# A change to a kernel

A Trainium2 kernel in raw Bass. Each change is traced through the code before it is run; then its result is given, and at the end why.

## The inputs

From the reference program:

~~~python
D_MODEL = 1024
BATCH = 1
SEQ = 256
DEPTH = 4
DEC_BATCH = 8
DEC_SEQ = 8
PAST_LEN = 1024
PAGE_SIZE = 128
N_MIXERS = 4
NL_CONV = (DEPTH + 3) // 4
NL_SWA = (DEPTH + 2) // 4
NL_POOL = (DEPTH + 1) // 4
NL_MLA = DEPTH // 4
D_FF = 4 * D_MODEL
CONV_WIDTH = 3
SWA_GROUPS = ((128, 1), (512, 4), (2048, 16))
N_SWA_GROUPS = 3
SWA_HEADS = 8
SWA_HEAD_DIM = 64
SWA_WIDTH = SWA_HEADS * SWA_HEAD_DIM
SWA_BLK = 128
SWA_SCALE = SWA_HEAD_DIM ** -0.5
POOL_WINDOWS = (2, 4, 8, 16)
POOL_GROUP = D_MODEL // 4
POOL_HIST = 15
MLA_HEADS = 8
Q_LORA = 384
KV_LORA = 256
QK_NOPE = 128
QK_ROPE = 64
V_DIM = 128
MLA_BLK = 128
MLA_SCALE = (QK_NOPE + QK_ROPE) ** -0.5
ROPE_BASE = 10000.0
EPS = 1e-6
NEG = -1e30
kernel_name = 'hybrid_conv_dilswa_pool_mla_adaln_step'
~~~

The reference program's inputs, by name, type and shape:

~~~text
x_prompt: float32 [1, 256, 1024]
x_sample: float32 [8, 8, 1024]
state_conv: float32 [1, 8, 2, 1024]
state_swa0: float32 [1, 8, 128, 2, 8, 64]
state_swa1: float32 [1, 8, 512, 2, 8, 64]
state_swa2: float32 [1, 8, 1024, 2, 8, 64]
state_pool: float32 [1, 8, 15, 1024]
cache_mla: float32 [1, 80, 128, 320]
page_table: int32 [8, 8]
c_prompt: float32 [1, 1024]
c_sample: float32 [8, 1024]
ada_w: float32 [4, 1024, 6144]
ada_b: float32 [4, 6144]
norm1_g: float32 [4, 1024]
norm2_g: float32 [4, 1024]
mlp_w1: float32 [4, 1024, 4096]
mlp_w2: float32 [4, 4096, 1024]
conv_w_in: float32 [1, 1024, 3072]
conv_k: float32 [1, 3, 1024]
conv_w_out: float32 [1, 1024, 1024]
swa_w_qkv: float32 [1, 1024, 4608]
swa_qn_g: float32 [1, 3, 64]
swa_kn_g: float32 [1, 3, 64]
swa_w_o: float32 [1, 512, 1024]
pool_w: float32 [1, 4, 256, 256]
pool_scale: float32 [1, 1024]
mla_w_qa: float32 [1, 1024, 384]
mla_g_qa: float32 [1, 384]
mla_w_qb: float32 [1, 384, 1536]
mla_w_kva: float32 [1, 1024, 320]
mla_g_kva: float32 [1, 256]
mla_w_kvb: float32 [1, 256, 2048]
mla_g_qn: float32 [1, 128]
mla_g_kn: float32 [1, 128]
mla_g_qr: float32 [1, 64]
mla_g_kr: float32 [1, 64]
mla_w_o: float32 [1, 1024, 1024]
~~~

## The kernel

This version passes the check below. Parts that the changes do not touch are left out, as marked.

~~~python
from contextlib import ExitStack
import numpy as np
import concourse.bass as bass
from concourse import mybir
F32 = mybir.dt.float32
F32R = mybir.dt.float32r
I32 = mybir.dt.int32
ALU = mybir.AluOpType
ACT = mybir.ActivationFunctionType
AX_X = mybir.AxisListType.X
P = 128
D = 1024
KD = D // P
TP = 256
NS, SS = 8, 8
TS = NS * SS
T = TP + TS
DEPTH = 4
PAST = 1024
EPS = 1e-6
NEG = -1e30
SWA = ((128, 1), (512, 4), (2048, 16))
G = 3
H = 8
SWA_HD = 64
SWA_W = H * SWA_HD
SWA_SCALE = SWA_HD ** -0.5
SWA_KEEP = [min(w, PAST) for w, _ in SWA]
OLD_BLOCKS = 9
S_BLOCKS = OLD_BLOCKS + G
PAGE, PAGES, N_PHYS = 128, PAST // 128, 80
LORA, ROPE, NOPE, VD, QL = 256, 64, 128, 128, 384
LAT = LORA + ROPE
# ... lines 34 to 38 left out
NCH = {"ada": [0] * 96}
for _l, _m in enumerate(({"conv_in": [2] * 12, "conv_out": [2] * 4},
# ... lines 41 to 46 left out
    if _l == 3:
        _out, _m1, _m2 = NCH.pop("mla_out"), NCH.pop("mlp1_3"), NCH.pop("mlp2_3")
# ... lines 49 to 73 left out
def tables():
# ... lines 75 to 106 left out
    half = ROPE // 2
# ... lines 108 to 120 left out
class Steps:
    def __init__(self, eng, sem):
        self.eng, self.sem, self.base, self.k = eng, sem, 0, 0
    def mark(self, ins):
        ins.then_inc(self.sem, 1)
        self.k += 1
    def link(self, ins):
        self.mark(ins)
        self.eng.wait_ge(self.sem, self.base + self.k)
    def enter(self, i, per):
        self.base0, self.per = self.base + self.k, per
# ... lines 132 to 135 left out
def build(nc, A, O):
    with ExitStack() as ctx:
        def sb(name, shape, dt=F32):
# ... lines 139 to 144 left out
        def sem(name):
            if name not in sems:
                sems[name] = ctx.enter_context(nc.semaphore(name))
            return sems[name]
# ... lines 149 to 167 left out
        def area(*shape, at=None):
            n = int(np.prod(shape))
            a = taken[0] if at is None else at
            if at is None:
                taken[0] += n
            assert a + n <= WORK, (a, n)
            names = "abcd"[:len(shape)]
            return work[:, a:a + n].rearrange(f"p ({' '.join(names)}) -> p {' '.join(names)}",
                                              **dict(zip(names, shape)))
        x_in, vec_in, c_in = area(3, D), area(3, P), area(D)
        cv_in, cv_b, cv_c, cv_v = area(D), area(KD, T), area(KD, T), area(KD, T)
        cv_p = area(KD, 2 + TP)
        cv_s = area(KD, NS, 2 + SS)
        cv_st, cv_out = area(KD, 2 + 2 * NS), area(D, at=WORK - D)
        ada_rows = area(2, D, at=20000)
        HIDDEN = 4 * KD * T
        hidden = area(4 * KD, T, at=0)
# ... lines 185 to 190 left out
        sw_q = area(12, T)
        sw_kt = area(2, SWA_W)
        sw_k, sw_v = area(12, T), area(3, G * SWA_W)
        both = taken[0]
        sw_sq, sw_s, sw_pT, sw_m = area(4, T), area(2, G * TP), area(2, 6, P), area(2, 4)
        taken[0] = both
        sd_q = area(12, NS, 2, SS)
# ... lines 198 to 203 stand in the diff
        pl_a, pl_b = area(2, HIST + TP), area(2, HIST + TP)
        pl_sa, pl_sb = area(2, NS, HIST + SS), area(2, NS, HIST + SS)
        pl_d, pl_out = area(KD, T), area(2, D)
        pl_in = area(D, at=2 * HIDDEN)
        taken[0] = 0
        ml_kvb = area(2, H, NOPE + VD, at=WORK - 4096)
        ml_qn, ml_wkT, ml_qp = area(H, T), area(H, LORA), area(H, T)
        ml_lat, ml_rope, ml_tok, ml_qa = area(2, T), area(T), area(3, LAT), area(3, T)
        ml_sq, ml_rot = area(4, T), area(2, T)
        both = taken[0]
        ml_V, ml_k, ml_s = area(2, H, VD), area(H, TP), area(2, TP)
        ml_pT, ml_m = area(2, 2, P), area(2, 4)
        taken[0] = both
        md_q, md_qr = area(2, NS, H, SS), area(NS, H, SS)
        md_pg = [area(PAGES, LAT), area(PAGES, LAT, at=0)]
# ... lines 219 to 225 stand in the diff
        def tb(name, rows=P):
            return tab[0:rows, TAB[name]]
        ident, ones, halves = tb("ident"), tb("ones"), tb("halves")
        def vcol(row, parts=P):
# ... lines 230 to 235 stand in the diff
        VEC_DMAS = 16
        stores = [0]
        def store(eng, dst, src):
            eng.dma_start(dst, src).then_inc(sem("stored"), 16)
            stores[0] += 1
# ... lines 241 to 262 left out
        def _(sp):
# ... lines 264 to 303 left out
            def windows(n, kv, dst, done):
                def old(g):
                    return A[f"state_swa{g}"][0, bass.ds(n, 1)][:, :, kv]
                sp.dma_start(dst[:, 0, :], old(0).rearrange("n p h d -> (n p) (h d)")).then_inc(done, 16)
                sp.dma_start(dst[:, 1:5, :], old(1).rearrange("n (b p) h d -> (n p) b (h d)", p=P)).then_inc(done, 16)
                last = old(2).rearrange("n (b j r) h d -> (n b) j r (h d)", j=16, r=16)
                for b in range(4):
                    sp.dma_start(dst[:, 5 + b, :], last[b, :, 0:8, :]).then_inc(done, 16)
            windows(0, 0, sd_K[0], sem("swa_K_landed0"))
            windows(1, 0, sd_K[1], sem("swa_K_landed1"))
            windows(0, 1, sd_V, sem("swa_V_landed"))
            with sp.Fori(0, NS // 2 - 1) as i:
                for half in range(2):
                    n = 2 * i + half
                    sp.wait_ge(sem("swd_keys_turned"), 12 * n + 12)
                    windows(n + 2, 0, sd_K[half], sem(f"swa_K_landed{half}"))
                    sp.wait_ge(sem("swd_pv"), n + 1)
                    windows(n + 1, 1, sd_V, sem("swa_V_landed"))
            sp.wait_ge(sem("swd_pv"), NS - 1)
            windows(NS - 1, 1, sd_V, sem("swa_V_landed"))
# ... lines 324 to 333 left out
            def pages(n, half):
                for j in range(PAGES):
                    phys = sp.value_load(pages_sb[0:1, bass.ds(n * PAGES + j, 1)], min_val=0, max_val=N_PHYS - 1)
                    sp.dma_start(md_pg[half][:, j, :], A["cache_mla"][0, bass.ds(phys, 1)].rearrange("a p e -> (a p) e"))\
                      .then_inc(sem(f"pages_landed{half}"), 16)
            pages(0, 0)
            pages(1, 1)
            with sp.Fori(1, NS // 2) as i:
                for half in range(2):
                    sp.wait_ge(sem("md_pv"), 2 * i + half - 1)
# ... lines 344 to 356 left out
        def _(gp):
# ... lines 358 to 383 left out
            for i, (g, t) in enumerate(KEY_TILES):
                gp.wait_ge(sem("key_tile_copied"), i + 1)
                if t < 2:
                    r0 = t * P if g else 0
                    dst, rows = O[f"swa{g}_p"][0, 0, r0:r0 + P, 0].rearrange("p h d -> p (h d)"), P
                else:
                    r0 = O[f"swa{g}_s"].shape[2] - SS
                    dst, rows = O[f"swa{g}_s"][0, :, r0:r0 + SS, 0].rearrange("n s h d -> n s (h d)"), TS
                gp.dma_start(dst, sw_kt[0:rows, i % 2, :]).then_inc(sem(f"key_tile_stored{i % 2}"), 16)
# ... lines 393 to 396 left out
            gp.dma_start(O["mla_p"].rearrange("a b (t p) e -> p (a b t) e", p=P), ml_tok[:, 0:2, :]).then_inc(sem("latent_rows_stored"), 16)
            gp.dma_start(O["mla_s"].rearrange("a n s e -> (a n s) e"), ml_tok[0:TS, 2, :]).then_inc(sem("latent_rows_stored"), 16)
# ... lines 399 to 408 left out
        def _(act):
# ... lines 410 to 421 left out
            def vec_rows(row, n, src, col=0):
                act.dma_start(vec_in[row - 256:row - 256 + n, 2, col:col + src.shape[-1]], src).then_inc(vecs, 16)
# ... lines 424 to 459 left out
            def copy_chunk(phase, u, c, dst, m=P, n=T):
                a = chunk_no(phase, u, c)
                wait_chunk(act, phase, u, c)
                act.activation(dst, bank[a % 4][0:m, 0:n], ACT.Copy).then_inc(acc_free[a % 4], 1)
            def rms(name, phase, chunks, items, sq, n=T):
# ... lines 465 to 472 left out
                for i, (u, c, m, dst) in enumerate(chunks):
# ... lines 474 to 481 left out
                    act.activation(dst, bank[a % 4][0:m, 0:n], ACT.Copy).then_inc(acc_free[a % 4], 1)
                for i in range(roots, len(items)):
                    root(i)
            def prompt_attention(name, s, pT, m, scale, blocks):
                for j in range(17):
                    if j < 16:
                        act.wait_ge(sem(f"{name}_max"), j + 1)
                        w = blocks(j % 2) * P
                        act.activation(s[:, j % 2, 0:w], s[:, j % 2, 0:w], ACT.Exp, bias=m[:, j % 2, 1:2],
                                       scale=scale, accum_out=m[:, j % 2, 2:3]).then_inc(sem(f"{name}_exp"), 1)
                    if j >= 1:
                        i = j - 1
                        act.wait_ge(sem(f"{name}_turned"), i + 1)
                        if i >= 2:
                            act.wait_ge(sem(f"{name}_pv"), i - 1)
# ... lines 497 to 502 left out
            def decode_exp(name, n, s, p, scale):
                act.wait_ge(sem(f"{name}_sub"), n + 1)
                act.activation(p, s, ACT.Exp, scale=scale).then_inc(sem(f"{name}_exp"), 1)
# ... lines 506 to 591 left out
            for t in range(3):
                rows = P if t < 2 else TS
                act.wait_ge(sem("latent_turned"), t + 1)
                act.activation(ml_tok[0:rows, t, :], bank[4 + t % 2][0:rows, 0:LAT], ACT.Copy).then_inc(sem("latent_tok"), 1)
# ... lines 596 to 603 left out
            for h in range(H):
                act.wait_ge(sem("wk_turned"), h + 1)
                act.activation(ml_wkT[:, h, :], bank[6 + h % 2][:, 0:LORA], ACT.Copy).then_inc(sem("wk_copied"), 1)
            prompt_attention("mlp", ml_s, ml_pT, ml_m, MLA_SCALE, lambda b: b + 1)
            def page_squares(k, first=False, j=0):
                act.wait_ge(sem("md_keys"), k + 2 if not first else 1)
# ... lines 610 to 614 left out
            def mla_pages(n, between=None):
                for j in range(PAGES + 1):
                    if j < PAGES:
                        act.wait_ge(sem("md_turned"), PAGES * n + j + 1)
# ... lines 619 to 624 left out
                act.wait_ge(sem("md_reduced"), PAGES * n + PAGES + 1)
# ... lines 626 to 644 left out
        def _(pe):
# ... lines 646 to 649 left out
            def turn(dst, src, m):
                return pe.transpose(dst, src, ident[0:m, 0:m])
            def unit(phase, u, kc, cols, chunks, rhs, n=T):
# ... lines 653 to 655 left out
                for c, (col, m, ks) in enumerate(chunks):
# ... lines 657 to 661 left out
                    mm.then_inc(sem("unit_done" if c == len(chunks) - 1 else "early_chunk_done"), 1)
# ... lines 663 to 687 left out
            def mlp(l):
# ... lines 689 to 706 left out
                with pe.Fori(0, 4) as i:
                    for u in range(4):
                        for c in range(2):
                            a = a1 + 2 * u + c
                            pe.wait_ge(acc_free[a % 4], a // 4 + 2 * i)
                            products(a, b1 + u, u, c, lambda k: h_hi[:, k, :], lambda k: h_lo[:, k, :], i,
                                     ready=h_ready if u == c == 0 else None)\
# ... lines 714 to 813 left out
            def prompt_attention(name, s, pT, blocks, scores, values):
                for j in range(18):
# ... lines 816 to 819 left out
                    if 1 <= j <= 16:
                        i = j - 1
                        pe.wait_ge(sem(f"{name}_normed"), i + 1)
# ... lines 823 to 827 left out
                    if j >= 2:
                        i = j - 2
                        pe.wait_ge(sem(f"{name}_pT"), i + 1)
                        values(i // 2, i % 2, i % 2).then_inc(sem(f"{name}_pv"), 1)
            def swa_scores(hd, b):
                o = 64 * (hd % 2)
                n = (b + 1) * P
                for g in range(G):
                    j = 4 * g + hd // 2
                    dst = bank[2 * b + (g // 2 if b else 0)]
                    col = (g % 2) * n if b else g * n
# ... lines 839 to 841 left out
            def swa_values(hd, b, buf):
# ... lines 843 to 846 left out
                for x in range(nb):
                    g, t = x // (b + 1), x % (b + 1)
                    v = sw_v[:, t, g * SWA_W + hd * 64:g * SWA_W + (hd + 1) * 64]
# ... lines 850 to 852 left out
            prompt_attention("swp", sw_s, sw_pT, lambda b: G * (b + 1), swa_scores, swa_values)
            pe.wait_ge(sem("swa_prompt_done"), 1)
            def swa_turn_and_score(n, half):
                for c in range(5):
                    if c < 4:
                        for i, (b0, nb) in enumerate(((0, 4), (4, 4), (8, 1))):
                            if c > 0 or not isinstance(n, int) or n > 0:
                                pe.wait_ge(sem("swd_keys"), 12 * n + 3 * (c - 1) + i + 1)
                            for b in range(b0, b0 + nb):
                                mm = turn(bank[4 + i][:, (b - b0) * P:(b - b0 + 1) * P], sd_K[half][:, b, c * P:(c + 1) * P], P)
                            mm.then_inc(sem("swd_keys_turned"), 1)
                    if c >= 1:
# ... lines 865 to 868 left out
                        def q(g):
                            return sd_q[:, 4 * g + x, bass.ds(n, 1), :, :].rearrange("p a h s -> p (a h s)")
                        for b in range(OLD_BLOCKS):
                            g = 0 if b == 0 else 1 if b < 5 else 2
                            col = (b % 8) * 64 + x * 16
                            pe.matmul(bank[b // 8][:, col:col + 16], sd_KT[:, x % 2, b * P:(b + 1) * P], q(g), start=True, stop=True)
                        for g in range(G):
                            col = (1 + g) * 64 + x * 16
                            mm = pe.matmul(bank[1][0:TS, col:col + 16], sw_k[:, 4 * g + x, TP:T], q(g), start=True, stop=True)
                        mm.then_inc(sem("swd_scored"), 1)
# ... lines 879 to 925 stand in the diff
            pe.wait_ge(sem("pool_state_landed"), 16)
            for k in range(KD):
                mm = turn(bank[6 + k // 4][:, (k % 4) * P:(k % 4) * P + NS * HIST], pl_in[0:NS * HIST, k * P:(k + 1) * P], NS * HIST)
            mm.then_inc(sem("pool_hist_turned"), 1)
            wait_banks(pe, "pool")
            for i in range(4):
                m, c0 = (P, P) if i < 2 else (TS, TP)
                for k in range(4):
                    mm = turn(bank[i][0:m, k * P:(k + 1) * P], hT[:, 4 * (i % 2) + k, c0:c0 + m], P)
# ... lines 935 to 965 left out
            for i in range(1 + H):
                if i == 0:
                    pe.wait_ge(sem("kva_norm_done"), 2)
                    src = ml_rope[0:ROPE, :]
                else:
                    pe.wait_ge(sem("qb_norm_done"), 2 * i)
                    src = ml_qp[0:ROPE, i - 1, :]
                if i >= 2:
                    pe.wait_ge(sem("rot_read"), i - 1)
                pe.matmul(bank[6 + i % 2][0:ROPE, 0:T], tb("rot", ROPE), src, start=True, stop=True).then_inc(sem("rot"), 1)
# ... lines 976 to 1004 left out
            for hd in range(H):
# ... lines 1006 to 1008 left out
                turn(bank[6 + hd % 2][:, P:2 * P], ml_kvb[:, 1, hd, 0:NOPE], P).then_inc(sem("wk_turned"), 1)
            wait_banks(pe, "mla_out")
            pe.wait_ge(sem("mk_norm_done"), H)
            pe.wait_ge(sem("wk_copied"), H)
            pe.wait_ge(sem("rope_done"), 1 + H)
# ... lines 1014 to 1025 left out
            pe.wait_ge(sem("mlp_out"), H)
# ... lines 1027 to 1039 left out
            def mla_turn_and_score(n, half):
                def q():
                    return [md_q[:, c, bass.ds(n, 1), :, :].rearrange("p a h s -> p (a h s)") for c in range(2)]
                qr = md_qr[0:ROPE, bass.ds(n, 1), :, :].rearrange("p a h s -> p (a h s)")
                dyn = not isinstance(n, int) or n > 0
                for j in range(PAGES + 1):
                    k = PAGES * n + j
                    if j < PAGES:
# ... lines 1048 to 1051 left out
                        for c in range(2):
                            turn(bank[6][:, c * P:(c + 1) * P], md_pg[half][:, j, c * P:(c + 1) * P], P)
                        turn(bank[6][0:ROPE, 2 * P:3 * P], md_pg[half][:, j, 2 * P:LAT], P).then_inc(sem("md_turned"), 1)
# ... lines 1055 to 1066 left out
                        for c in range(2):
                            pe.matmul(bank[4][:, x * 64:(x + 1) * 64], md_lT[:, c, x, :], q()[c], start=c == 0, stop=c == 1)
                        pe.matmul(bank[5][:, x * 64:(x + 1) * 64], md_rT[0:ROPE, x, :], qr, start=True, stop=True)
                for c in range(2):
                    pe.matmul(bank[6][0:TS, 384:448], ml_lat[:, c, TP:T], q()[c], start=c == 0, stop=c == 1)
# ... lines 1072 to 1088 stand in the diff
                for c in range(2):
                    mm = pe.matmul(bank[hd % 4][:, 0:TS], ml_kvb[:, c, hd, NOPE:], md_o[:, c, hd, :], start=c == 0, stop=c == 1)
                mm.then_inc(sem("md_o"), 1)
            pe.wait_ge(sem("md_o_copied"), H)
            pairs("mla_out", 4, KD, lambda k: ml_o[:, k, :])
            mlp(3)
            pe.wait_ge(sem("x_ready"), 9)
            for i in range(6):
                t = i // 2
                m = P if t < 2 else TS
                for k in range(4):
                    mm = turn(bank[i][0:m, k * P:(k + 1) * P], xT[:, 4 * (i % 2) + k, t * P:t * P + m], P)
                mm.then_inc(sem("y_turned"), 1)
        @block.vector
        def _(dve):
            own = Steps(dve, sem("vector_steps"))
            def seq(ap):
                return ap.rearrange("p (n s) -> p n s", s=SS)
            def norm(ni, split=False):
# ... lines 1108 to 1110 left out
                own.link(dve.reciprocal(rstd[:, 0, :], rstd[:, 0, :]))
                for k in range(KD):
                    dve.tensor_tensor(hT[:, k, :], xT[:, k, :], rstd[:, 0, :], ALU.mult).then_inc(sem("normed"), 1)
                dve.wait_ge(sem("normed"), KD * (ni + 1))
                hs = hT[:, :, TP:T].rearrange("p k (n s) -> p k n s", s=SS)
                def cols(base):
                    return mod[:, base:base + KD, 1:1 + NS].unsqueeze(3).to_broadcast([P, KD, NS, SS])
# ... lines 1118 to 1124 left out
            def update(a, x, gate_p, gate_s, par, freed, last):
# ... lines 1126 to 1130 left out
                ins = dve.tensor_tensor(x[:, TP:T], x[:, TP:T], stmp[:, par, :], ALU.add)
                if last:
                    ins.then_inc(sem("x_ready"), 1)
# ... lines 1134 to 1140 left out
            def mlp(l):
                b1, a1, a2 = UNIT0[f"mlp1_{l}"], CHUNK0[f"mlp1_{l}"], CHUNK0[f"mlp2_{l}"]
                def weights_lo(u, i=0):
                    for half in range(2):
                        words = slice(half * SLOT // 2, (half + 1) * SLOT // 2)
                        dve.wait_ge(sem("weights_hi"), 64 * l + 2 * u + half + 1 + 8 * i)
# ... lines 1147 to 1152 left out
                with dve.Fori(0, 4) as i:
                    for u in range(4):
                        for c in range(2):
# ... lines 1156 to 1160 left out
                            dve.tensor_tensor(raw, raw, raw, ALU.mult).then_inc(sem("hidden_squared"), 1)
# ... lines 1162 to 1164 left out
                            dve.tensor_tensor(lo, raw, hi, ALU.subtract).then_inc(sem("hidden_ready"), 1)
# ... lines 1166 to 1174 left out
            def rms(name, phase, chunks, items, gains_of, n=T):
                for i, (idx, m, _) in enumerate(items):
# ... lines 1177 to 1180 left out
                    for x, g in zip(idx, gains):
                        u, c, _, dst = chunks[x]
                        wait_read(dve, chunk_no(phase, u, c))
                        if g is None:
                            ins = dve.tensor_tensor(dst, dst, r, ALU.mult)
                        else:
                            ins = dve.scalar_tensor_tensor(dst, dst, g, r, ALU.mult, ALU.mult)
                    ins.then_inc(sem(f"{name}_done"), 1)
# ... lines 1189 to 1191 left out
            dve.tensor_tensor(silu_c[:, :, :].rearrange("p k c -> p (k c)"),
                              bank[5][:, 0:KD * 9], c_tmp[:, 1, :], ALU.mult).then_inc(sem("silu_ready"), 1)
# ... lines 1194 to 1219 left out
            for k in range(KD):
# ... lines 1221 to 1237 left out
                dve.tensor_tensor(cv_b[:, k, :], cv_b[:, k, :], cv_v[:, k, :], ALU.mult).then_inc(sem("conv_mixed"), 1)
# ... lines 1239 to 1246 left out
            def prompt_attention(name, s, m, scale, blocks, add, out):
                for j in range(18):
                    if j < 16:
# ... lines 1250 to 1254 left out
                        w = blocks(j % 2) * P
                        own.link(dve.tensor_reduce(m[:, j % 2, 0:1], s[:, j % 2, 0:w], AX_X, ALU.max))
                        dve.tensor_scalar(m[:, j % 2, 1:2], m[:, j % 2, 0:1], -scale, None, ALU.mult).then_inc(sem(f"{name}_max"), 1)
                    if 1 <= j <= 16:
                        i = j - 1
                        w = blocks(i % 2) * P
                        dve.wait_ge(sem(f"{name}_exp"), i + 1)
                        own.link(dve.reciprocal(m[:, i % 2, 3:4], m[:, i % 2, 2:3]))
                        dve.tensor_scalar(s[:, i % 2, 0:w], s[:, i % 2, 0:w], m[:, i % 2, 3:4], None, ALU.mult)\
                           .then_inc(sem(f"{name}_normed"), 1)
                    if j >= 2:
                        out(j - 2)
            def swa_add(b, s):
                mask = tb("swa_prompt").rearrange("p (b g k) -> p b g k", b=2, g=G)[:, b]
                if b == 0:
                    return dve.tensor_tensor(s[:, 0:G * P].rearrange("p (g k) -> p g k", g=G),
                                             bank[0][:, 0:G * P].rearrange("p (g k) -> p g k", g=G), mask[:, :, 0:P], ALU.add)
                dve.tensor_tensor(s[:, 0:512].rearrange("p (g k) -> p g k", g=2),
                                  bank[2][:, :].rearrange("p (g k) -> p g k", g=2), mask[:, 0:2, :], ALU.add)
                return dve.tensor_tensor(s[:, 512:768], bank[3][:, 0:TP], mask[:, 2, :], ALU.add)
            def swa_out(i):
                if i % 4 == 3:
                    pair = i // 4
                    dve.wait_ge(sem("swp_pv"), i + 1)
# ... lines 1279 to 1286 stand in the diff
            own.link(dve.tensor_copy(c_tmp[0:1, 0, 0:1], c_tmp[0:1, 0, 1:2]))
            dve.tensor_copy(c_tmp[0:1, 0, 0:1], c_tmp[0:1, 0, 1:2]).then_inc(sem("swa_prompt_done"), 1)
            old = tb("swa_old").rearrange("p (b s) -> p b s", s=SS)
            new = tb("swa_new").rearrange("p (n g s) -> p n g s", n=NS, g=G)
            def maxima(name, s, m, blocks):
                dve.tensor_reduce(m[:, 0, :], s.rearrange("p b x -> p x b"), AX_X, ALU.max).then_inc(sem(f"{name}_max"), 1)
            def swa_masked(n):
                dve.wait_ge(sem("swd_scored"), 4 * n + 4)
                if not isinstance(n, int) or n > 0:
                    dve.wait_ge(sem("swd_exp"), n)
                def hs(ap):
                    return ap.rearrange("p b (h s) -> p b h s", s=SS)
                dve.tensor_tensor(hs(sd_S[:, 0:8, :]), hs(bank[0][:, :].rearrange("p (b x) -> p b x", x=64)),
                                  old[:, 0:8, :].unsqueeze(2).to_broadcast([P, 8, H, SS]), ALU.add)
                dve.tensor_tensor(hs(sd_S[:, 8:9, :]), hs(bank[1][:, 0:64].rearrange("p (b x) -> p b x", x=64)),
                                  old[:, 8:9, :].unsqueeze(2).to_broadcast([P, 1, H, SS]), ALU.add)
                mask = new[0:TS, bass.ds(n, 1), :, :].rearrange("p a g s -> p (a g) s").unsqueeze(2).to_broadcast([TS, G, H, SS])
                dve.tensor_tensor(hs(sd_S[0:TS, OLD_BLOCKS:, :]), hs(bank[1][0:TS, 64:256].rearrange("p (b x) -> p b x", x=64)),
                                  mask, ALU.add).then_inc(sem("swd_masked"), 1)
                dve.wait_ge(sem("swd_masked"), n + 1)
# ... lines 1307 to 1337 stand in the diff
            dve.memset(pl_p[:, :, 0:HIST], 0.0)
            dve.wait_ge(sem("pool_hist_turned"), 1)
            for i in range(2):
                hist = bank[6 + i][:, :].rearrange("p (k x) -> p k x", k=4)[:, :, 0:NS * HIST].rearrange("p k (n r) -> p k n r", r=HIST)
                dve.tensor_copy(pl_s[:, 4 * i:4 * i + 4, :, 0:HIST], hist)
# ... lines 1343 to 1345 left out
            own.link(dve.tensor_copy(pl_s[:, :, :, HIST:], hT[:, :, TP:T].rearrange("p k (n s) -> p k n s", s=SS)))
            rc = tb("pool_rc").rearrange("p (g t) -> p g t", g=4)
            for g, w in enumerate(POOL_W):
                k = slice(2 * g, 2 * g + 2)
                sp_, ss_ = pl_p[:, k, :], pl_s[:, k, :, :]
                reach = 1
                while reach < w:
                    dp, ds_ = (pl_a, pl_sa) if reach in (1, 4) else (pl_b, pl_sb)
                    lo = 2 * reach - 1
                    own.mark(dve.tensor_tensor(dp[:, :, lo:], sp_[:, :, lo:], sp_[:, :, reach - 1:HIST + TP - reach], ALU.add))
                    own.link(dve.tensor_tensor(ds_[:, :, :, lo:], ss_[:, :, :, lo:], ss_[:, :, :, reach - 1:HIST + SS - reach], ALU.add))
                    sp_, ss_, reach = dp, ds_, 2 * reach
                ds_ = pl_d[:, k, TP:T].rearrange("p k (n s) -> p k n s", s=SS)
                own.mark(dve.tensor_tensor(pl_d[:, k, 0:16], sp_[:, :, HIST:HIST + 16],
                                           rc[:, g, :].unsqueeze(1).to_broadcast([P, 2, 16]), ALU.mult))
                own.mark(dve.scalar_tensor_tensor(pl_d[:, k, 16:TP], sp_[:, :, HIST + 16:], 1.0 / w, hT[:, k, 16:TP], ALU.mult, ALU.subtract))
                own.link(dve.scalar_tensor_tensor(ds_, ss_[:, :, :, HIST:], 1.0 / w,
                                                  hT[:, k, TP:T].rearrange("p k (n s) -> p k n s", s=SS), ALU.mult, ALU.subtract))
                dve.tensor_tensor(pl_d[:, k, 0:16], pl_d[:, k, 0:16], hT[:, k, 0:16], ALU.subtract).then_inc(sem("pooled"), 1)
# ... lines 1365 to 1371 left out
            for i in range(1 + H):
                x = ml_rope[0:ROPE, :] if i == 0 else ml_qp[0:ROPE, i - 1, :]
                dve.wait_ge(sem("rot"), i + 1)
                dve.tensor_tensor(ml_rot[0:ROPE, i % 2, :], bank[6 + i % 2][0:ROPE, 0:T], tb("sin", ROPE), ALU.mult)\
                   .then_inc(sem("rot_read"), 1)
                dve.wait_ge(sem("rot_read"), i + 1)
                own.link(dve.tensor_tensor(x, x, tb("cos", ROPE), ALU.mult))
# ... lines 1379 to 1390 left out
                    dve.tensor_copy(ml_o[:, hd, 0:TP], bank[6 + hd % 2][:, 0:TP]).then_inc(sem("mlp_out"), 1)
            prompt_attention("mlp", ml_s, ml_m, MLA_SCALE, lambda b: b + 1, mla_add, mla_out)
            for hd in range(H):
                dve.wait_ge(sem("md_q"), hd + 1)
                dve.tensor_copy(md_q[:, :, :, hd, :], bank[4 + hd % 2][:, 0:2 * TS].rearrange("p (c n s) -> p c n s", c=2, s=SS))\
# ... lines 1396 to 1403 stand in the diff
            dve.tensor_reduce(md_ss[0:TS, PAGES, :], md_sq[0:TS, :].rearrange("p (h d) -> p h d", h=H), AX_X, ALU.add)\
               .then_inc(sem("md_reduced"), 1)
            dve.wait_ge(sem("md_std"), 1)
            own.link(dve.reciprocal(md_ss[0:TS, PAGES, :], md_ss[0:TS, PAGES, :]))
            dve.tensor_copy(c_tmp[0:1, 0, 0:1], c_tmp[0:1, 0, 1:2]).then_inc(sem("mla_prompt_done"), 1)
            lat_mask = tb("mla_new").rearrange("p (n s) -> p n s", s=SS)
            def hs(ap):
                return ap.rearrange("p (b h s) -> p b h s", h=H, s=SS)
            def mla_masked(n):
                for j in range(PAGES):
                    k = PAGES * n + j
                    dve.wait_ge(sem("md_squared"), k + 2)
                    dve.tensor_reduce(md_ss[:, j, :], md_sq[:, :].rearrange("p (h d) -> p h d", h=H), AX_X, ALU.add)\
                       .then_inc(sem("md_reduced"), 1)
                dve.wait_ge(sem("md_std"), n + 2)
                rk = md_ss[:, 0:PAGES, :]
                own.link(dve.reciprocal(rk, rk))
                dve.wait_ge(sem("md_scored"), n + 1)
                if not isinstance(n, int) or n > 0:
                    dve.wait_ge(sem("md_exp"), n)
                s_old = md_S[:, 0:PAGES, :].rearrange("p b x -> p (b x)")
                s_new = md_S[0:TS, PAGES, :]
                own.mark(dve.tensor_tensor(hs(s_old), hs(bank[4][:, :]), rk.unsqueeze(3).to_broadcast([P, PAGES, H, SS]), ALU.mult))
                own.link(dve.tensor_tensor(s_new.rearrange("p (h s) -> p h s", s=SS), bank[6][0:TS, 384:448].rearrange("p (h s) -> p h s", s=SS),
                                           md_ss[0:TS, PAGES, :].unsqueeze(2).to_broadcast([TS, H, SS]), ALU.mult))
                own.mark(dve.tensor_tensor(s_old, s_old, bank[5][:, :], ALU.add))
                own.link(dve.tensor_tensor(s_new, s_new, bank[6][0:TS, 448:512], ALU.add))
                mask = lat_mask[0:TS, bass.ds(n, 1), :].to_broadcast([TS, H, SS])
                dve.tensor_tensor(s_new.rearrange("p (h s) -> p h s", s=SS), s_new.rearrange("p (h s) -> p h s", s=SS), mask, ALU.add)\
# ... lines 1433 to 1445 stand in the diff
            mixer_update("mla_out", 3)
            mlp(3)
INPUTS = ["x_prompt", "x_sample", "state_conv", "state_swa0", "state_swa1", "state_swa2", "state_pool", "cache_mla",
          "page_table", "c_prompt", "c_sample", "ada_w", "ada_b", "norm1_g", "norm2_g", "mlp_w1", "mlp_w2", "conv_w_in",
          "conv_k", "conv_w_out", "swa_w_qkv", "swa_qn_g", "swa_kn_g", "swa_w_o", "pool_w", "pool_scale", "mla_w_qa",
          "mla_g_qa", "mla_w_qb", "mla_w_kva", "mla_g_kva", "mla_w_kvb", "mla_g_qn", "mla_g_kn", "mla_g_qr", "mla_g_kr",
          "mla_w_o"]
OUTPUTS = [("y_prompt", (1, TP, D)), ("y_sample", (NS, SS, D)), ("conv_p", (1, 1, 2, D)), ("conv_s", (1, NS, 2, D)),
           ("swa0_p", (1, 1, 128, 2, H, SWA_HD)), ("swa0_s", (1, NS, 128, 2, H, SWA_HD)),
           ("swa1_p", (1, 1, 256, 2, H, SWA_HD)), ("swa1_s", (1, NS, 512, 2, H, SWA_HD)),
           ("swa2_p", (1, 1, 256, 2, H, SWA_HD)), ("swa2_s", (1, NS, 1032, 2, H, SWA_HD)),
           ("pool_p", (1, 1, HIST, D)), ("pool_s", (1, NS, HIST, D)), ("mla_p", (1, 1, TP, LAT)), ("mla_s", (1, NS, SS, LAT))]
def kernel(**inputs):
# ... lines 1459 to 1463 left out
    A = {name: nc.dram_tensor(f"in_{name}", a.shape, mybir.dt.from_np(a.dtype), kind="ExternalInput").ap()
         for name, a in arrays.items()}
    O = {name: nc.dram_tensor(f"out_{name}", shape, F32, kind="ExternalOutput").ap() for name, shape in OUTPUTS}
    build(nc, A, O)
    r = run_bass_kernel_spmd(nc, [{f"in_{name}": a for name, a in arrays.items()}], core_ids=[0])
    return tuple(r.results[0][f"out_{name}"] for name, _ in OUTPUTS)
~~~

## The check

Each version is built for the chip and then run in the instruction-level simulator with its race detector on. The run must end, and the outputs must be finite and agree with the reference within bounds. A version can fail by a data race, a semaphore race, a deadlock, NaN or inf, wrong values, a read of memory that it has not written, or a refusal by the build. The simulator fills memory that was never written with NaN and refuses most reads of bytes that still belong to an earlier tile.

## Change 1, to the kernel above

~~~diff
--- before.py
+++ after.py
@@ -198,6 +198,7 @@
         sd_K = [area(OLD_BLOCKS, SWA_W), area(OLD_BLOCKS, SWA_W, at=0)]
         sd_V, sd_KT = area(OLD_BLOCKS, SWA_W), area(2, OLD_BLOCKS * P)
         sd_S, sd_P, sd_m = area(S_BLOCKS, 64), area(S_BLOCKS, 64), area(5, 64)
+        sd_tok = area(SWA_W)
         sw_o = hT[:, 0:4, :]
         taken[0] = 0
         pl_p, pl_s = area(KD, HIST + TP), area(KD, NS, HIST + SS)
@@ -219,7 +220,7 @@
         md_lT, md_rT = area(2, PAGES, PAGE), area(PAGES, PAGE)
         md_sq, md_ss = area(H * NOPE), area(PAGES + 1, H)
         md_S, md_P, md_m = area(PAGES + 1, 64), area(PAGES + 1, 64), area(5, 64)
-        md_o = area(2, H, TS)
+        md_o, md_tok = area(2, H, TS), area(LORA)
         assert taken[0] <= WORK - 4096
         ml_o = hT
         y_out = area(3, D, at=10240)
@@ -230,6 +231,7 @@
             return vec[0:parts, row // P, row % P:row % P + 1]
         def vcols(row, n):
             return vec[:, row // P, row % P:row % P + n]
+        AT_SUM, AT_TURNED, AT_SPREAD = slice(256, 257), slice(320, 448), slice(448, 512)
         bank = [ctx.enter_context(nc.psum_tensor(f"bank{i}", [P, 512], F32)) for i in range(8)]
         landed = [sem(f"weights_landed{i}") for i in range(RING)]
         acc_free = [sem(f"acc_free{i}") for i in range(4)]
@@ -879,47 +881,59 @@
             def decode_max(name, n, m):
                 pe.wait_ge(sem(f"{name}_max"), n + 1)
                 pe.wait_ge(sem(f"{name}_out"), n + 1)
-                turn(bank[7][:, 128:256], m[:, 0:2, :].rearrange("p a x -> p (a x)"), P).then_inc(sem(f"{name}_max_turned"), 1)
+                if name == "md":
+                    pe.wait_ge(sem("md_normed"), n + 1)
+                turn(bank[7][:, AT_TURNED], m[:, 0:2, :].rearrange("p a x -> p (a x)"), P).then_inc(sem(f"{name}_max_turned"), 1)
                 pe.wait_ge(sem(f"{name}_diag"), n + 1)
-                pe.matmul(bank[7][:, 256:320], ones[0:64, :], m[0:64, 2, :], start=True, stop=True)\
+                pe.matmul(bank[7][:, AT_SPREAD], ones[0:64, :], m[0:64, 2, :], start=True, stop=True)\
                   .then_inc(sem(f"{name}_max_spread"), 1)
-            def swa_decode_values(n):
-                pe.wait_ge(sem("swd_exp"), n + 1)
-                for b in range(S_BLOCKS):
-                    pe.matmul(bank[7][:, 320:384], ones, sd_P[:, b, :], start=b == 0, stop=b == S_BLOCKS - 1)
+            def decode_values(name, n, dst, total, blocks):
+                pe.wait_ge(sem(f"{name}_exp"), n + 1)
+                pe.wait_ge(sem(f"{name}_out"), n + 2)
+                for b, (p, v) in enumerate(blocks):
+                    pe.matmul(dst, p, v, start=b == 0, stop=b == len(blocks) - 1)
+                for b, (p, _) in enumerate(blocks):
+                    mm = pe.matmul(total, p, ones[0:p.shape[0], 0:1], start=b == 0, stop=b == len(blocks) - 1)
+                mm.then_inc(sem(f"{name}_pv"), 1)
+            def swa_decode_values(n, half):
                 pe.wait_ge(sem("swa_V_landed"), 96 * (n + 1))
-                for c in range(4):
-                    for b in range(S_BLOCKS):
-                        p = sd_P[:, b, c * 16:(c + 1) * 16]
-                        if b < OLD_BLOCKS:
-                            v = sd_V[:, b, c * P:(c + 1) * P]
-                        else:
-                            col = (b - OLD_BLOCKS) * SWA_W + c * P
-                            v, p = sw_v[0:TS, 2, col:col + P], p[0:TS]
-                        mm = pe.matmul(bank[7][:, 384 + c * 16:384 + (c + 1) * 16], v, p, start=b == 0, stop=b == S_BLOCKS - 1)
-                mm.then_inc(sem("swd_pv"), 1)
-            def decode(name, m, ready, values, load_sem, per):
+                decode_values("swd", n, bank[2][0:64, :], bank[3][0:64, AT_SUM],
+                              [(sd_P[:, b, :], sd_V[:, b, :]) for b in range(OLD_BLOCKS)]
+                              + [(sd_P[0:TS, OLD_BLOCKS + g, :], sw_v[0:TS, 2, g * SWA_W:(g + 1) * SWA_W]) for g in range(G)])
+            def decode_turn(name, n, tok, chunks, dst, spread_read=False):
+                pe.wait_ge(sem(f"{name}_normed"), n + 2)
+                if spread_read:
+                    pe.wait_ge(sem(f"{name}_sub"), n + 2)
+                for c in range(chunks):
+                    mm = pe.matmul(dst[:, c * 64:(c + 1) * 64], tok[0:64, c * P:(c + 1) * P], ident[0:64, 0:64], start=True, stop=True)
+                mm.then_inc(sem(f"{name}_result_turned"), 1)
+            def decode(name, m, ready, values, finish, load_sem, per):
                 def fetched(half, rounds):
                     pe.wait_ge(sem(f"{load_sem}{half}"), per * rounds)
                 fetched(0, 1)
                 ready(0, 0)
+                decode_max(name, 0, m)
+                fetched(1, 1)
+                ready(1, 1)
+                values(0, 0)
                 with pe.Fori(0, NS // 2 - 1) as i:
-                    decode_max(name, 2 * i, m)
-                    fetched(1, i + 1)
-                    ready(2 * i + 1, 1)
-                    values(2 * i, 0)
                     decode_max(name, 2 * i + 1, m)
+                    finish(2 * i, False)
                     fetched(0, i + 2)
                     ready(2 * i + 2, 0)
                     values(2 * i + 1, 1)
-                decode_max(name, NS - 2, m)
-                fetched(1, NS // 2)
-                ready(NS - 1, 1)
-                values(NS - 2, 0)
+                    decode_max(name, 2 * i + 2, m)
+                    finish(2 * i + 1, False)
+                    fetched(1, i + 2)
+                    ready(2 * i + 3, 1)
+                    values(2 * i + 2, 0)
                 decode_max(name, NS - 1, m)
+                finish(NS - 2, False)
                 values(NS - 1, 1)
-            decode("swd", sd_m, swa_turn_and_score, lambda n, half: swa_decode_values(n), "swa_K_landed", 96)
-            pe.wait_ge(sem("swd_out"), NS + 1)
+                finish(NS - 1, True)
+            decode("swd", sd_m, swa_turn_and_score, swa_decode_values,
+                   lambda n, end: decode_turn("swd", n, sd_tok, 4, bank[3]), "swa_K_landed", 96)
+            pe.wait_ge(sem("swd_out"), NS + 2)
             pairs("swa_out", 4, 4, lambda k: sw_o[:, k, :])
             mlp(1)
             norm(4)
@@ -1072,17 +1086,12 @@
                 pe.matmul(bank[6][0:TS, 448:512], ml_rope[:, TP:T], md_qr[:, bass.ds(n, 1), :, :].rearrange("p a h s -> p (a h s)"),
                           start=True, stop=True).then_inc(sem("md_scored"), 1)
             def mla_decode_values(n, half):
-                pe.wait_ge(sem("md_exp"), n + 1)
-                for b in range(PAGES + 1):
-                    pe.matmul(bank[7][:, 320:384], ones, md_P[:, b, :], start=b == 0, stop=b == PAGES)
-                for c in range(2):
-                    for b in range(PAGES + 1):
-                        v, p = ((md_pg[half][:, b, c * P:(c + 1) * P], md_P[:, b, :]) if b < PAGES
-                                else (ml_tok[0:TS, 2, c * P:(c + 1) * P], md_P[0:TS, b, :]))
-                        mm = pe.matmul(bank[7][:, 384 + c * 64:384 + (c + 1) * 64], v, p, start=b == 0, stop=b == PAGES)
-                mm.then_inc(sem("md_pv"), 1)
-            decode("md", md_m, mla_turn_and_score, mla_decode_values, "pages_landed", 16 * PAGES)
-            pe.wait_ge(sem("md_out"), NS + 1)
+                decode_values("md", n, bank[7][0:64, 0:LORA], bank[7][0:64, AT_SUM],
+                              [(md_P[:, b, :], md_pg[half][:, b, 0:LORA]) for b in range(PAGES)]
+                              + [(md_P[0:TS, PAGES, :], ml_tok[0:TS, 2, 0:LORA])])
+            decode("md", md_m, mla_turn_and_score, mla_decode_values,
+                   lambda n, end: decode_turn("md", n, md_tok, 2, bank[7][:, AT_TURNED], not end), "pages_landed", 16 * PAGES)
+            pe.wait_ge(sem("md_out"), NS + 2)
             for hd in range(H):
                 if hd >= 4:
                     pe.wait_ge(sem("md_o_copied"), hd - 3)
@@ -1279,8 +1288,8 @@
                     dve.tensor_copy(sw_o[:, pair, 0:TP], bank[6 + pair % 2][:, 0:TP]).then_inc(sem("swp_out"), 1)
             prompt_attention("swp", sw_s, sw_m, SWA_SCALE, lambda b: G * (b + 1), swa_add, swa_out)
             own.link(dve.memset(sd_q, 0.0))
-            dve.memset(sd_S[64:P, OLD_BLOCKS:, :], NEG)
-            dve.memset(sd_m, 0.0).then_inc(sem("swd_out"), 1)
+            dve.memset(sd_S[64:P, OLD_BLOCKS:, :], NEG).then_inc(sem("swd_normed"), 1)
+            dve.memset(sd_m, 0.0).then_inc(sem("swd_out"), 2)
             for x in range(2):
                 own.mark(dve.tensor_copy(sd_q[64 * x:64 * x + 64, :, :, x, :],
                                          sw_q[64 * x:64 * x + 64, :, TP:T].rearrange("p j (n s) -> p j n s", s=SS)))
@@ -1307,31 +1316,36 @@
                 maxima("swd", sd_S, sd_m, S_BLOCKS)
             def subtract(name, n, s, m, blocks):
                 dve.wait_ge(sem(f"{name}_max_turned"), n + 1)
-                own.link(dve.tensor_reduce(m[0:64, 1, 0:1], bank[7][0:64, 128:256], AX_X, ALU.max))
+                own.link(dve.tensor_reduce(m[0:64, 1, 0:1], bank[7][0:64, AT_TURNED], AX_X, ALU.max))
                 dve.tensor_scalar(m[0:64, 2, :], ident[0:64, 0:64], m[0:64, 1, 0:1], None, ALU.mult).then_inc(sem(f"{name}_diag"), 1)
                 dve.wait_ge(sem(f"{name}_max_spread"), n + 1)
-                dve.tensor_tensor(s, s, bank[7][:, 256:320].unsqueeze(1).to_broadcast([P, blocks, 64]), ALU.subtract)\
+                dve.tensor_tensor(s, s, bank[7][:, AT_SPREAD].unsqueeze(1).to_broadcast([P, blocks, 64]), ALU.subtract)\
                    .then_inc(sem(f"{name}_sub"), 1)
-            def swa_result(n):
-                dve.wait_ge(sem("swd_pv"), n + 1)
-                own.link(dve.reciprocal(sd_m[:, 3, :], bank[7][:, 320:384]))
+            def decode_norm(name, n, m, src, total, tok):
+                dve.wait_ge(sem(f"{name}_pv"), n + 1)
+                own.link(dve.reciprocal(m[0:64, 3, 0:1], total))
+                dve.tensor_scalar(tok[0:64, :], src, m[0:64, 3, 0:1], None, ALU.mult).then_inc(sem(f"{name}_normed"), 1)
+            def swa_pick(n):
+                dve.wait_ge(sem("swd_result_turned"), n + 1)
                 for x in range(2):
                     r = slice(64 * x, 64 * x + 64)
-                    def half(ap):
-                        return ap.rearrange("p (c x s) -> p c x s", x=2, s=SS)[:, :, x, :]
-                    ins = dve.tensor_tensor(sw_o[r, :, bass.ds(n * SS + TP, SS)], half(bank[7][r, 384:448]), half(sd_m[r, 3, :]), ALU.mult)
+                    own_rows = bank[3][r, SS * x:SS * x + 4 * 80].rearrange("p (c y) -> p c y", y=80)[:, :, 0:SS]
+                    ins = dve.tensor_copy(sw_o[r, :, bass.ds(n * SS + TP, SS)], own_rows)
                 ins.then_inc(sem("swd_out"), 1)
-            def decode(steps, first, second, result):
+            def decode(steps, first, norm_, second, pick):
                 first(0)
                 second(0)
                 with dve.Fori(0, NS - 1) as n:
                     own.enter(n, steps)
                     first(n + 1)
-                    result(n)
+                    norm_(n)
                     second(n + 1)
+                    pick(n)
                     own.leave(NS - 1)
-                result(NS - 1)
-            decode(2, swa_masked, lambda n: subtract("swd", n, sd_S, sd_m, S_BLOCKS), swa_result)
+                norm_(NS - 1)
+                pick(NS - 1)
+            decode(2, swa_masked, lambda n: decode_norm("swd", n, sd_m, bank[2][0:64, :], bank[3][0:64, AT_SUM], sd_tok),
+                   lambda n: subtract("swd", n, sd_S, sd_m, S_BLOCKS), swa_pick)
             mixer_update("swa_out", 1)
             mlp(1)
             norm(4)
@@ -1396,8 +1410,8 @@
                    .then_inc(sem("md_q_copied"), 1)
             own.mark(dve.tensor_copy(md_qr[0:ROPE].rearrange("p n h s -> p h n s"),
                                      ml_qp[0:ROPE, :, TP:T].rearrange("p h (n s) -> p h n s", s=SS)))
-            own.mark(dve.memset(md_S[64:P, PAGES:, :], NEG))
-            dve.memset(md_m, 0.0).then_inc(sem("md_out"), 1)
+            dve.memset(md_S[64:P, PAGES:, :], NEG).then_inc(sem("md_normed"), 1)
+            dve.memset(md_m, 0.0).then_inc(sem("md_out"), 2)
             dve.memset(md_qr[64:P], 0.0)
             dve.memset(ml_rope[64:P, :], 0.0)
             dve.wait_ge(sem("md_squared"), 1)
@@ -1433,13 +1447,12 @@
                    .then_inc(sem("md_read"), 1)
                 dve.wait_ge(sem("md_read"), n + 1)
                 maxima("md", md_S, md_m, PAGES + 1)
-            def mla_result(n):
-                dve.wait_ge(sem("md_pv"), n + 1)
-                own.link(dve.reciprocal(md_m[:, 3, :], bank[7][:, 320:384]))
-                dve.tensor_tensor(md_o[:, :, :, bass.ds(n * SS, SS)], bank[7][:, 384:512].rearrange("p (c h s) -> p c h s", c=2, s=SS),
-                                  md_m[:, 3, :].rearrange("p (h s) -> p h s", s=SS).unsqueeze(1).to_broadcast([P, 2, H, SS]), ALU.mult)\
+            def mla_pick(n):
+                dve.wait_ge(sem("md_result_turned"), n + 1)
+                dve.tensor_copy(md_o[:, :, :, bass.ds(n * SS, SS)], bank[7][:, AT_TURNED].rearrange("p (c h s) -> p c h s", c=2, s=SS))\
                    .then_inc(sem("md_out"), 1)
-            decode(7, mla_masked, lambda n: subtract("md", n, md_S, md_m, PAGES + 1), mla_result)
+            decode(7, mla_masked, lambda n: decode_norm("md", n, md_m, bank[7][0:64, 0:LORA], bank[7][0:64, AT_SUM], md_tok),
+                   lambda n: subtract("md", n, md_S, md_m, PAGES + 1), mla_pick)
             for hd in range(H):
                 dve.wait_ge(sem("md_o"), hd + 1)
                 dve.tensor_copy(ml_o[:, hd, TP:T], bank[hd % 4][:, 0:TS]).then_inc(sem("md_o_copied"), 1)
~~~

### Trace

**Step 1. Hunks in order.**
- `sd_tok = area(SWA_W)` adds 512 words per partition. `md_tok` adds 256.
- `AT_SUM`, `AT_TURNED`, `AT_SPREAD` are columns 256, 320:448 and 448:512.
- PE `decode_max` moves to those columns of bank 7, with an extra `md_normed` wait for md.
- `decode_values` makes probabilities the stationary operand. swd writes bank 2 rows 0:64 and bank 3 column 256. md writes bank 7 columns 0:256 and 256.
- `decode_turn` multiplies the token by identity, into bank 3 columns 0:256 (swd) or bank 7 320:448 (md).
- PE `decode` is re-pipelined. The final waits become `NS + 2`.
- DVE: the memsets now increment `_normed` by 1 and `_out` by 2. The md_S memset loses `own.mark`. `decode_norm`, `swa_pick`, `mla_pick` and a new loop order appear.

**Step 2. Space.** Is there room? `sd_tok` is 2 KiB per partition. If the swa areas start at word 0, they sum to 13312 up to `both`, then 1536 + 4608 + 4608 + 2304 + 768 + 768 + 320 = 28224, and 28736 with `sd_tok`. The md side reaches 11968 + 1536 + 2560 + 3072 + 1096 + 1472 + 1024 + 256 = 22984, held against `WORK - 4096`. `WORK` and the starting offset (lines 185 to 190) are left out. This stays open as a residual risk; no printed line makes it fail.

**Step 3. Operand shapes.** swd values: stationary `sd_P[:, b, :]` is [128, 64], moving `sd_V[:, b, :]` is [128, 512], output `bank[2][0:64, :]` is one full bank. The new-key blocks use K = 64 on both sides (`sd_P[0:TS, ...]`, `sw_v[0:TS, 2, ...]`). The sum uses `ones[0:p.shape[0], 0:1]`, N = 1. md: [128, 64] with [128, 256], then K = 64. `decode_turn`: stationary [64, 128], moving `ident[0:64, 0:64]`, output [128, 64]. The DVE reads one PSUM tensor per instruction and writes SBUF. All are legal by the Trainium skill's PSUM page.

**Step 4. Accumulation bits.** Could `start=True` on the sum clear an open group? In md both groups lie in bank 7, and a first matmul clears the bits of the whole bank in the written quadrants. The code runs all blocks into `dst` first, then all into `total`, so `dst` is closed when the clear comes. In swd they are different banks. The turns and spread are single-matmul groups, and only bits are cleared, so column 256 and columns 0:256 keep their data.

**Step 5. Which heads are picked?** Score column is x*16 + a*8 + s, with head 2x + a, so it is head*8 + s. The turned result has channel c*128 + p on partition p at column c*64 + head*8 + s. For rows 64x.., head 2c + x gives column c*80 + 8x. `own_rows` takes `SS * x` with stride 80 and 8 columns: for x = 1, c = 3 that is 248:256, inside the written 256. md: (c h s) over 128 columns is what `md_o` expects. Values agree.

**Step 6. Semaphore values, first trips.** `_out` starts at 2, `_normed` at 1.
- PE: ready 0, max 0 (`_out` ≥ 1, md `_normed` ≥ 1), ready 1, values 0 (`_exp` ≥ 1, `_out` ≥ 2), max 1 (`_max` ≥ 2, md `_normed` ≥ 2).
- DVE: first 0, second 0, first 1, norm 0 (`_pv` ≥ 1; `_normed` becomes 2), second 1, pick 0.
- finish 0 waits `_normed` ≥ 2 and, for md, `_sub` ≥ 2, which second 1 supplies once PE's max 1 is done. Then pick 0 makes `_out` 3, which values 1 needs.

Middle, n = 4: values 4 waits `_out` ≥ 6, which is picks 0 to 3. Last: finish 7 waits `_normed` ≥ 9 = 1 + 8, and the end waits `_out` ≥ 10 = 2 + 8. No cycle is found among the printed waits.

**Step 7. Loop indices and loaders.** Three trips: max 1..6, finish 0..5, ready 2..7, values 1..6, then 7 in the tail. Each index occurs once. Half 1 with n = 2i + 3 is round i + 2, matching `fetched(1, i + 2)`. SP loads K(2) after `swd_keys_turned` 12, V(1) after `swd_pv` 1, K(3) after 24, V(2) after pv 2. PE reaches those conditions before needing the data. For md, pages(2) waits `md_pv` 1, from values 0, ahead of ready 2; pages(3) waits 2, from values 1, ahead of ready 3. This runs through.

**Step 8. Bank 7 in md.** The PSUM page warns that PE and DVE on one bank and quadrant collide even at different columns. Each PE write, then:
- turn n+1: norm n reads bank 7, and `md_normed` ≥ n + 2 covers it; pick n-1 is covered by the earlier values n wait.
- spread: `md_diag` follows the maximum's read.
- finish n: `pe.wait_ge(sem(f"{name}_sub"), n + 2)` covers the spread's reader.
- values n+1: `_out` ≥ n + 3 covers pick n, and `_exp` covers subtract.
- finish 7: no subtract is pending, so the dropped wait costs nothing.

Between finish n and values n+1 comes ready n+2, printed on banks 4, 5 and 6. Lines 1055 to 1066 are left out; whether they touch bank 7 columns 0:128 is not shown.

**Step 9. Banks 2, 3 and 7 in swd.** Does max n+1 overwrite the spread that subtract n reads? `swd_max` n + 2 comes after `swa_masked(n+1)` waited `swd_exp` ≥ n + 1, and exp waits `swd_sub`, so no. Bank 3: finish n waits norm n, values n+1 waits pick n. Bank 2 has only norm as reader, gated the same way. During pick n, PE's ready n+2 uses 0, 1, 4, 5 and 6. Before decode, `swa_prompt_done` orders the prompt's reads of banks 2 and 3.

**Step 10. Token and scratch reuse.** norm n+1 rewrites `tok` after pick n waited `_result_turned` n + 1, raised by the last turn. `exp` n+1 rewrites the probabilities only after sub n+1, which follows norm n and its `_pv` wait. `m[0:64, 3, 0:1]` is written and linked before `tensor_scalar` reads it.

**Step 11. DVE bookkeeping.** `own` steps per trip: swd has subtract 1 and norm 1, so 2; md has 5 in masked, then 1 and 1, so 7. Both match. Does removing `own.mark` from the md_S memset leave its later read unordered? `own.link(dve.reciprocal(md_ss[0:TS, PAGES, :], ...))` comes after it on the strict FIFO Vector queue and is waited for before `maxima`. The sd_S memset likewise precedes later linked copies. All `_normed` and `_out` increments come from DVE alone.

**Step 12. Increment by 2.** The Trainium skill's overview speaks of compute increments of 1; `then_inc(sem("swd_out"), 2)` departs from that. It states no refusal of a larger one, and the counts need 2, so only a little doubt remains.

**Step 13. Weighing.** No certain fault appears. What remains is unseen: `WORK`, the hidden md lines, and the increment of 2. The riskiest new access is the md turn into bank 7 beside the DVE's reads of that bank, closed by the `md_normed` wait in `decode_max` and the `md_sub` wait in `decode_turn`. The forecast is a pass.

Verdict before the run: it passes the check (chance of passing: 79 in 100).

### Result

The version passed the check.

## Why change 1 passed

A near version failed with a data race:

~~~text
PsumBankConflict: PSUM bank conflict (core 0): PE WRITE(bank3) and the earlier DVE READ(bank3) both use PSUM bank 3, partitions 0-31, and nothing orders them: the earlier instruction is DVE instruction #499 and engine PE is only synchronized with DVE instructions through #498.
Prior Instruction I-11011 : DVE TensorCopy out=[dt.float32@hT_set:R[DVE_tmp_11018][[2560, 64], [320, 4], [1, 8]]] in=[dt.float32@bank3_set:[[512, 64], [80, 4], [1, 8]]] 
[cut]
~~~

From that version to this one:

~~~diff
--- before.py
+++ after.py
@@ -890,5 +890,5 @@
             def decode_values(name, n, dst, total, blocks):
                 pe.wait_ge(sem(f"{name}_exp"), n + 1)
-                pe.wait_ge(sem(f"{name}_normed"), n + 1)
+                pe.wait_ge(sem(f"{name}_out"), n + 2)
                 for b, (p, v) in enumerate(blocks):
                     pe.matmul(dst, p, v, start=b == 0, stop=b == len(blocks) - 1)
@@ -903,5 +903,4 @@
             def decode_turn(name, n, tok, chunks, dst, spread_read=False):
                 pe.wait_ge(sem(f"{name}_normed"), n + 2)
-                pe.wait_ge(sem(f"{name}_out"), n + 2)
                 if spread_read:
                     pe.wait_ge(sem(f"{name}_sub"), n + 2)
~~~

The near version broke in bank 3. `decode_values` writes the swd total to `bank[3][0:64, AT_SUM]`, and `swa_pick` reads other columns of that bank in the same partitions. The guard is `pe.wait_ge(sem(f"{name}_out"), n + 2)`: `swd_out` starts at 2, so values n + 1 waits for n + 3, that is, picks 0 to n.

The near version had `pe.wait_ge(sem(f"{name}_normed"), n + 1)` there. For values n + 1 that covers only norm n. Its `_out` wait stood in `decode_turn`: finish n waited for n + 2, picks 0 to n - 1. Pick n was left open. The message names the DVE TensorCopy reading bank 3, input pattern `[80, 4], [1, 8]`, which is `swa_pick`. The PE write is not named; likely it is the total of values n + 1. Its `swd_exp` wait reaches back to the subtract of n + 1, and the next DVE compute instruction is pick n, which fits "only synchronized with DVE instructions through #498".

The deciding rule, in the message and the Trainium skill's PSUM page, goes by bank and partitions, not by columns. On a chip, the page says, such a collision raises an error and the reader mostly gets wrong data. The near version on a chip: not run.

Dropping the wait from `decode_turn` costs nothing, because values n has already made the same wait before finish n.

The trace in hindsight. The forecast was right. Step 9 decided it: "values n+1 waits pick n" is the ordering that the near version lacked; step 8 gives the same for bank 7. Step 13 ranked bank 7 in md as riskiest, while the near failure sat in bank 3. Recounted: 28736 and 22984 words, 2 and 7 `own` steps, final waits of 9 and 10. Steps 2 and 8 left `WORK` and hidden md lines open, and step 12 the increment of 2; the result settles all three for build and simulator, not for the chip. Steps 7 and 9 also rest partly on left-out lines.

To carry over. When matmul outputs are re-pipelined into a PSUM bank that VectorE also reads at other columns, check for each write which iteration's last reader its wait covers, counting the semaphore's starting value; a wait on an earlier reader of the bank does not cover a later one.
